# A change to a kernel

A Trainium2 kernel in Tile. Each change is traced through the code before it is run; then its result is given, and at the end why.

## The inputs

From the reference program:

~~~python
D_MODEL = 1024
BATCH = 1
SEQ = 256
DEPTH = 2
GRID_W = 64
CTX_LEN = 256
EPS = 1e-6
CONV_WIDTH = 512
CONV_K = 3
DA_HEADS = 4
DA_HEAD_DIM = 64
DA_V_DIM = 2 * DA_HEAD_DIM
DA_WIDTH = DA_HEADS * DA_V_DIM
EVEN_IN = 3 * CONV_WIDTH + 3 * DA_WIDTH
EVEN_MIX = CONV_WIDTH + DA_WIDTH
Q_BLOCK = 128
ROPE_BASE = 10000.0
LRU_WIDTH = 1024
LRU_BLOCKS = 8
LRU_BLOCK = LRU_WIDTH // LRU_BLOCKS
LRU_CONV_K = 4
LRU_C = 8.0
N_GROUPS = 4
EXPERTS_PER_GROUP = 4
N_EXPERTS = N_GROUPS * EXPERTS_PER_GROUP
D_EXPERT = 512
TOP_K = 2
N_EVEN = (DEPTH + 1) // 2
N_ODD = DEPTH // 2
kernel_name = "hybrid_conv_diffattn_rglru_hmoe_dit"
~~~

The reference program's inputs, by name, type and shape:

~~~text
x: float32 [1, 256, 1024]
c: float32 [1, 1024]
ctx: float32 [1, 256, 1024]
c_ctx: float32 [1024]
ada_w: float32 [2, 1024, 6144]
ada_b: float32 [2, 6144]
norm_mix: float32 [2, 1024]
norm_ffn: float32 [2, 1024]
ev_w_in: float32 [1, 1024, 3072]
ev_conv_w: float32 [1, 3, 512]
ev_conv_b: float32 [1, 512]
ev_q_norm: float32 [1, 64]
ev_k_norm: float32 [1, 64]
ev_lam_q1: float32 [1, 64]
ev_lam_k1: float32 [1, 64]
ev_lam_q2: float32 [1, 64]
ev_lam_k2: float32 [1, 64]
ev_sub_norm: float32 [1, 128]
ev_w_out: float32 [1, 1024, 1024]
od_w_in: float32 [1, 1024, 2048]
od_conv_w: float32 [1, 2, 4, 1024]
od_conv_b: float32 [1, 2, 1024]
od_w_a: float32 [1, 2, 8, 128, 128]
od_b_a: float32 [1, 2, 1024]
od_w_x: float32 [1, 2, 8, 128, 128]
od_b_x: float32 [1, 2, 1024]
od_lam: float32 [1, 2, 1024]
od_w_out: float32 [1, 1024, 1024]
moe_w_grp: float32 [2, 1024, 4]
moe_b_grp: float32 [2, 4]
moe_w_rt: float32 [2, 1024, 4, 4]
moe_b_rt: float32 [2, 4, 4]
moe_w_gate: float32 [2, 16, 1024, 512]
moe_w_up: float32 [2, 16, 1024, 512]
moe_w_down: float32 [2, 16, 512, 1024]
~~~

## The kernel

This version passes the check below. Parts that the changes do not touch are left out, as marked.

~~~python
import math
from collections import deque
from contextlib import ExitStack, nullcontext
import concourse.bass as bass
import concourse.tile as tile
from concourse import mybir
from concourse._compat import with_exitstack
F = mybir.dt.float32
R = mybir.dt.float32r
BF = mybir.dt.bfloat16
I32 = mybir.dt.int32
AF = mybir.ActivationFunctionType
ALU = mybir.AluOpType
AX = mybir.AxisListType.X
D = 1024
KD = 8
NT = 4
NU = 22
NP = 9
EPS = 1e-6
NE = 16
NL = 2
CAP0 = 128
CAP1 = 64
BIG = 4096
HEADS = 4
HD = 64
LAM0 = 0.8 - 0.6 * math.exp(-0.3 * 0)
@with_exitstack
def backbone(ctx: ExitStack, tc: tile.TileContext, a: dict, out: bass.AP):
    nc = tc.nc
    V, S, G, T = nc.vector, nc.scalar, nc.gpsimd, nc.tensor
    cst = ctx.enter_context(tc.tile_pool(name="cst", bufs=1))
    ps = ctx.enter_context(tc.tile_pool(name="ps", bufs=1, space=bass.MemoryType.PSUM))
    dr = ctx.enter_context(tc.tile_pool(name="dr", bufs=1, space=bass.MemoryType.DRAM))
    def view(t, shape, dt=F):
        n = math.prod(shape[1:])
        if dt != F:
            t = t.bitcast(dt)
        t = t[0:shape[0], 0:n]
        if len(shape) > 2:
            names = "abcd"[:len(shape) - 1]
            t = t.rearrange(f"p ({' '.join(names)}) -> p {' '.join(names)}", **dict(zip(names[1:], shape[2:])))
        return t
    class Ring:
        def __init__(self, pool, name, n, m):
            self.tiles = [pool.tile([128, m], F, name=f"{name}{i}") for i in range(n)]
            self.i = -1
        def next(self, shape, dt=F):
            self.i = (self.i + 1) % len(self.tiles)
            return view(self.tiles[self.i], shape, dt)
    zs_ring = Ring(ps, "bz", 4, 512)
    as_ring = Ring(ps, "ba", 4, 512)
    units = deque(range(NU))
    held = {}
    piece_turn = [0]
    def bank(shape, tag="a"):
        return (zs_ring if tag == "z" else as_ring).next(shape)
    def place(tag, n, shape, name, dt):
        m = n * 4 // mybir.dt.size(dt)
        return view(cst.tile([128, m], dt, name=name, tag=tag, bufs=1), shape)
    def piece(shape, name, dt=F):
        piece_turn[0] = (piece_turn[0] + 1) % NP
        return place(f"piece{piece_turn[0]}", 512, shape, name, dt)
    def unit(shape, name, dt=F):
        i = units.popleft()
        t = place(f"unit{i}", 2048, shape, name, dt)
        held[id(t)] = (t, i)
        return t
    def give(*vs):
        for v in vs:
            units.append(held.pop(id(v))[1])
    smalls = {}
    def small(shape, name, dt=F):
        key = (name, tuple(shape))
        if key not in smalls:
            smalls[key] = cst.tile(shape, dt, name=f"{name}_{len(smalls)}")
        return smalls[key]
    todo = deque()
    loaded = deque()
    ahead = [0]
    def load_ahead(n=None):
        if n is not None:
            ahead[0] = n
        while todo and todo[0] and len(loaded) < ahead[0] and units:
            key, shape, src = todo.popleft()
            w = unit(shape, "w")
            nc.sync.dma_start(w, src)
            loaded.append((key, w))
    def resume(n):
        assert todo.popleft() is None
        load_ahead(n)
    def wtile(key):
        if not loaded:
            load_ahead(1)
        k, w = loaded.popleft()
        assert k == key, (k, key)
        load_ahead()
        return w
    def used(*ws):
        give(*ws)
        load_ahead()
    turn = [0]
    def lo_engine():
        turn[0] += 1
        return G if turn[0] % 6 == 0 else V
    def split(hi, lo, src, eng=None, first=None):
        if first is None:
            S.activation(hi, src, AF.Copy)
        else:
            first.tensor_copy(hi, src)
        (eng or lo_engine()).tensor_sub(lo, src, hi.bitcast(F))
    def split_w(w, **engines):
        p = [unit(list(w.shape), "wsp", R) for _ in range(2)]
        c = w.shape[1] // 2
        for i in range(2):
            split(*[t[:, i * c:(i + 1) * c] for t in p], w[:, i * c:(i + 1) * c], **engines)
        used(w)
        return p
    final = [None]
    def mm3(o, l, r, start, stop):
        T.matmul(o, l[0], r[0], start=start, stop=False)
        T.matmul(o, l[0], r[1], start=False, stop=False)
        final[0] = T.matmul(o, l[1], r[0], start=False, stop=stop)
    def part(t, k):
        return [h[k // 4][:, k % 4] for h in t]
    def tokens_by(actT, key, nb):
        o = [bank([128, 512], "z") for _ in range(nb)]
        for k0 in range(0, KD, 4):
            p = split_w(wtile((*key, k0)))
            for kk in range(4):
                k = k0 + kk
                at = part(actT, k)
                for b in range(nb):
                    mm3(o[b], [t[:, b * 128:(b + 1) * 128] for t in at], [t[:, kk] for t in p], k == 0, k == KD - 1)
            give(*p)
        return o
    def split_cols(w, m, eng=None):
        p = unit([128, 2, KD, 128], "wsp", R)
        for k0 in (0, 4):
            split(p[:, 0, k0:k0 + 4], p[:, 1, k0:k0 + 4], w[:, k0:k0 + 4, m * 128:(m + 1) * 128], eng)
        return p
    def rows_by(actT, key, cols, between=lambda: None):
        w = wtile(key)
        o = None
        for m in range(2):
            p = split_cols(w, m)
            if m == 1:
                used(w)
            if m * cols % 512 == 0:
                o = bank([128, 512], "z")
            r = o[:, m * cols % 512:m * cols % 512 + cols]
            for k in range(KD):
                mm3(r, [p[:, i, k] for i in range(2)], [t[:, 0:cols] for t in part(actT, k)], k == 0, k == KD - 1)
                if k == 3:
                    between()
            give(p)
            between()
            yield r
    evict_turn = [0]
    def evict(dst, src):
        evict_turn[0] += 1
        if evict_turn[0] % 2:
            S.activation(dst, src, AF.Copy)
        else:
            V.tensor_copy(dst, src)
    pi = piece([128, 128], "pi", I32)
    G.iota(pi, pattern=[[1, 128]], base=0, channel_multiplier=-1)
    ident = cst.tile([128, 128], F, name="ident")
    V.tensor_scalar(ident, pi, 0.0, None, op0=ALU.is_equal)
    before = cst.tile([128, 128], BF, name="before")
    V.tensor_scalar(before, pi, 0.0, None, op0=ALU.is_gt)
    ones_bf = cst.tile([128, 128], BF, name="ones_bf")
    V.memset(ones_bf, 1.0)
    io16 = cst.tile([128, 16], F, name="io16")
    G.iota(io16, pattern=[[1, 16]], base=0, channel_multiplier=0, allow_small_or_imprecise_dtypes=True)
    slot0 = cst.tile([128, 128], F, name="slot0")
    G.iota(slot0, pattern=[[1, 128]], base=0, channel_multiplier=0, allow_small_or_imprecise_dtypes=True)
    slot1 = cst.tile([128, 2, 64], F, name="slot1")
    G.iota(slot1, pattern=[[BIG, 2], [1, 64]], base=0, channel_multiplier=0, allow_small_or_imprecise_dtypes=True)
    fld = cst.tile([128, 2, NT, 3], F, name="fld")
    tok = cst.tile([128, NT], F, name="tok")
    G.iota(tok, pattern=[[128, NT]], base=-BIG, channel_multiplier=1, allow_small_or_imprecise_dtypes=True)
    for i in range(2):
        V.tensor_copy(fld[:, i, :, 0], tok)
        V.tensor_scalar(fld[:, i, :, 1], tok, float(512 * i), None, op0=ALU.add)
    xt = {}
    def load_x(s):
        n = ("x", "ctx")[s]
        xt[s] = unit([128, 2, D], "x" + n)
        nc.sync.dma_start(xt[s], a[n].rearrange("o (b p) d -> p (o b) d", p=128))
    def xb(b):
        return xt[b // 2][:, b % 2]
    cT = cst.tile([128, KD, 2], F, name="cT")
    nc.sync.dma_start(cT, a["cT"])
    normT = cst.tile([128, 2, KD], F, name="normT")
    nc.sync.dma_start(normT, a["normT"])
    def w_ada(l, g):
        todo.extend((("ada", l, g, k), [128, 2048], a["ada_w"][l, k * 128:(k + 1) * 128, g * 2048:(g + 1) * 2048])
                    for k in range(KD))
    def w_half(key, src):
        todo.extend(((*key, k0), [128, 4, 512], src[:, k0:k0 + 4]) for k0 in (0, 4))
    def w_rows(key, src):
        todo.append((key, [128, KD, 256], src))
    def w_first(l, es):
        for n in ("wg", "wu"):
            for k0 in (0, 4):
                todo.extend(((n, l, e, k0), [128, 4, 512], a[n][l, e][:, k0:k0 + 4]) for e in es)
    def w_second(l, es):
        for h in range(2):
            todo.extend((("wd", l, e, h), [128, 4, 512], a["wd"][l, e, h]) for e in es)
# ... lines 212 to 239 left out
    for e in range(0, NE, 2):
        if e < NE - 2:
            w_first(1, [e + 2, e + 3])
        w_second(1, [e, e + 1])
    load_ahead(2)
    load_x(0)
    load_ahead(4)
    load_x(1)
    load_ahead(7)
    def constants():
        r = {}
        def load(n, shape, src, t=None):
            r[n] = cst.tile(shape, F, name=n) if t is None else view(t, shape)
            G.dma_start(r[n], src)
        def rows(n, m):
            return bass.AP(tensor=a[n].tensor, offset=a[n].offset, ap=[[0, 128], [1, m]])
        t = unit([128, 8, 256], "ev")
        q = t[:, 4]
        load("rope", [128, 2, 2, HD], a["rope"], t[:, 0])
        load("lamv", [128, 4, HD], rows("lamv", 4 * HD), t[:, 1])
        r["ev"] = t
        load("qkg", [128, 2, HD], rows("qkg", 2 * HD), q)
        load("subT", [128, 1], a["subT"])
        load("ecw", [128, 4, 4], a["ecw"])
        load("ocw", [128, 2, KD, 8], a["ocw"])
        load("wr", [128, 2, KD, 20], a["wr"])
        load("br", [128, 2, 20], rows("br", 40))
        return r
    sT = cst.tile([128, KD, 32], F, name="sT")
    V.memset(sT, 0.0)
    S.activation(sT[:, :, 0:2], cT, AF.Silu)
    scales, rows = {}, {}
    vectors = cst.tile([128, 512], F, name="vectors")
    V.memset(vectors, 0.0)
    def ada(l, g, tag="z"):
        m = bank([128, 512], tag)
        r = vectors
        for s in range(2):
            G.dma_start(r[s::32], a["ada_b"][l, g * 2048:(g + 1) * 2048].rearrange("(j c) -> j c", j=4))
        if g == 2:
            gains = piece([64, 512], "gains")
            V.memset(gains, 0.0)
            for s in range(2):
                G.dma_start(gains[s::32], a["norm_ffn"][l].rearrange("(j c) -> j c", j=2))
        for k in range(KD):
            w = wtile(("ada", l, g, k))
            for j in range(4):
                T.matmul(m[32 * j:32 * j + 32], sT[:, k], w[:, j * 512:(j + 1) * 512],
                         start=(k == 0), stop=(k == KD - 1), tile_position=(0, 32 * j))
            used(w)
            if k < KD - 1:
                yield
        V.tensor_add(r, m, r)
        if g == 2:
            V.scalar_tensor_tensor(r[0:64], r[0:64], 1.0, gains, op0=ALU.add, op1=ALU.mult)
        if g:
            rows[l, g] = dr.tile([2, 4, 512], F, name=f"rows{l}{g}")
            for s in range(2):
                nc.sync.dma_start(rows[l, g][s], r[s::32])
        yield
    def run(steps):
        for _ in steps:
            pass
    def mixer_scales(l):
        p = bank([128, 4, 128])
        for c in range(4):
            T.transpose(p[:, c], vectors[:, c * 128:(c + 1) * 128], ident)
        A = cst.tile([128, 2, KD], F, name=f"A{l}")
        B = cst.tile([128, 2, KD], F, name=f"B{l}")
        for s in range(2):
            for h in range(2):
                V.tensor_copy(B[:, s, 4 * h:4 * h + 4], p[:, :, 32 * h + s])
                V.scalar_tensor_tensor(A[:, s, 4 * h:4 * h + 4], p[:, :, 64 + 32 * h + s], 1.0,
                                       normT[:, l, 4 * h:4 * h + 4], op0=ALU.add, op1=ALU.mult)
        scales[l] = A, B
    def row_tile(t, l, v, s):
        src = rows[l, v // 2][s, 2 * (v % 2):2 * (v % 2) + 2]
        nc.sync.dma_start(t, bass.AP(tensor=src.tensor, offset=src.offset, ap=[[0, 128], [1, D]]))
    def gate_rows(l, v, ns):
        t = unit([128, 2, D], "gates")
        for s in range(ns):
            row_tile(t[:, s], l, v, s)
        return t
    warmed = small([128, 1], "warmed")
    def warm(f, after):
        with tc.issue_after(after.ins):
            S.activation(warmed, ident[:, 0:1], f)
    def rsqrt(dst, ss, n, shape, tag=""):
        v = small(shape, "rs_v" + tag)
        V.tensor_scalar(v, ss, 1.0 / n, EPS, op0=ALU.mult, op1=ALU.add)
        y = small(shape, "rs_y" + tag)
        S.activation(y, v, AF.Sqrt)
        V.reciprocal(y, y)
        t = small(shape, "rs_t" + tag)
        V.tensor_mul(t, y, y)
        V.tensor_mul(t, t, v)
        V.tensor_scalar(t, t, -0.5, 1.5, op0=ALU.mult, op1=ALU.add)
        V.tensor_mul(dst, y, t)
    def normed_T(l, ready=lambda s: None):
        if l == 0:
            tiles = [[unit([128, 4, 512], "hT", R) for _ in range(2)] for _ in range(2)]
            hT = [[[t[:, :, s * 256:(s + 1) * 256] for t in h] for h in tiles] for s in range(2)]
        else:
            tiles = [[unit([128, KD, 256], "hT", R) for _ in range(2)] for _ in range(2)]
            whole = unit([128, KD, 256], "hw")
            hT = [[[t[:, 0:4], t[:, 4:8]] for t in pair] for pair in tiles]
        ss = small([128, NT], "ss")
        AB = scales[l]
        for s in range(2):
            ready(s)
            for b in (2 * s, 2 * s + 1):
                S.activation(piece([128, D], "sq", BF), xb(b), AF.Square, accum_out=ss[:, b:b + 1])
            r = small([128, 2], f"rstd{s}")
            rsqrt(r, ss[:, 2 * s:2 * s + 2], float(D), [128, 2], f"x{s}")
            xn = unit([128, 2, D], "xn")
            for b in range(2):
                V.tensor_scalar(xn[:, b], xb(2 * s + b), r[:, b:b + 1], None, op0=ALU.mult)
            if l == 0 or s == 1:
                give(xt[s])
            for k in range(0, KD, 2):
                p = bank([128, 2, 256])
                for i in range(2):
                    for b in range(2):
                        T.transpose(p[:, i, b * 128:(b + 1) * 128], xn[:, b, (k + i) * 128:(k + i + 1) * 128], ident)
                h = whole[:, k:k + 2] if l and not s else piece([128, 2, 256], "hk")
                A, B = [[t[:, s, k + i:k + i + 1] for i in range(2)] for t in AB]
                V.tensor_scalar(h[:, 0], p[:, 0], A[0], B[0], op0=ALU.mult, op1=ALU.add)
                S.activation(h[:, 1], p[:, 1], AF.Identity, scale=A[1], bias=B[1])
                split(*[t[k // 4][:, k % 4:k % 4 + 2] for t in hT[s]], h)
            give(xn)
        return tiles if l == 0 else (tiles, hT, whole)
    def add_gated(b, h, y, g):
        hs = slice(h * 512, (h + 1) * 512)
        t = piece([128, 512], "gy")
        V.tensor_mul(t, y, g[:, hs])
        V.tensor_add(xb(b)[:, hs], xb(b)[:, hs], t)
    def out_proj(mixT, key, nb, gates):
        for h in range(2):
            ws = [split_w(wtile((key, h, k0))) for k0 in (0, 4)]
            for b in range(nb):
                y = bank([128, 512], "z")
                for k in range(KD):
                    mm3(y, [t[:, b * 128:(b + 1) * 128] for t in part(mixT, k)],
                        [t[:, k % 4] for t in ws[k // 4]], k == 0, k == KD - 1)
                add_gated(b, h, y, gates[:, b // 2])
            give(*ws[0], *ws[1])
    def even_mixer():
        lam = small([128, 4], "lam")
        pr = piece([128, HD], "lpr")
        for i in range(2):
            V.scalar_tensor_tensor(pr, lamv[:, 2 * i], 1.0, lamv[:, 2 * i + 1], op0=ALU.mult, op1=ALU.mult,
                                   accum_out=lam[:, i:i + 1])
        S.activation(lam[:, 0:2], lam[:, 0:2], AF.Exp)
        V.tensor_sub(lam[:, 2:3], lam[:, 0:1], lam[:, 1:2])
        V.tensor_scalar(lam[:, 3:4], lam[:, 2:3], LAM0, -1.0, op0=ALU.add, op1=ALU.mult)
        gs = small([128, 1], "gs")
        V.tensor_scalar(gs, subT, 1.0 - LAM0, None, op0=ALU.mult)
        cg, sg = [view(consts["ev"][:, 2 + i], [128, 2, 2, HD]) for i in range(2)]
        for t in range(2):
            gb = qkg[:, t:t + 1, :].to_broadcast([128, 2, HD])
            V.tensor_mul(cg[:, t], rope[:, 0], gb)
            V.tensor_mul(sg[:, t, :, 0:32], rope[:, 1, :, 0:32], qkg[:, t:t + 1, 32:64].to_broadcast([128, 2, 32]))
            V.tensor_mul(sg[:, t, :, 32:64], rope[:, 1, :, 32:64], qkg[:, t:t + 1, 0:32].to_broadcast([128, 2, 32]))
        load_ahead(5)
        hT = normed_T(0)
        def heads(t, banks):
            raw = unit([128, NT, 512], "raw")
            ss = small([128, NT, 8], "qss")
            for b, p in enumerate(banks):
                S.activation(raw[:, b], p, AF.Copy)
                sq = piece([128, 512], "qsq")
                G.tensor_mul(sq, raw[:, b], raw[:, b])
                V.tensor_reduce(ss[:, b], sq.rearrange("p (g d) -> p g d", d=HD), axis=AX, op=ALU.add)
            r = small([128, NT, 8], "qr")
            rsqrt(r, ss, float(HD), [128, NT, 8], "q")
            for b in range(NT):
                rb = r[:, b, :, None].to_broadcast([128, 8, HD])
                rw = raw[:, b].rearrange("p (g d) -> p g d", d=HD)
                t1 = piece([128, 8, HD], "r1")
                if b < 2:
                    t2 = piece([128, 8, 2, 32], "r2")
                    V.tensor_mul(t1, rw, cg[:, t, b:b + 1].to_broadcast([128, 8, HD]))
                    for i in range(2):
                        G.tensor_mul(t2[:, :, i], rw[:, :, 32 * (1 - i):32 * (2 - i)],
                                     sg[:, t, b][:, None, 32 * i:32 * i + 32].to_broadcast([128, 8, 32]))
                    V.tensor_add(t1, t1, t2.rearrange("p g i d -> p g (i d)"))
                else:
                    G.tensor_mul(t1, rw, qkg[:, t:t + 1].to_broadcast([128, 8, HD]))
                V.tensor_mul(rw, t1, rb)
            return raw
        def headsT(raw):
            tT = unit([128, HEADS, 512], "qT")
            for h in range(HEADS):
                p = bank([128, 512])
                for b in range(NT):
                    T.transpose(p[:, b * 128:(b + 1) * 128], raw[:, b, h * 128:(h + 1) * 128], ident)
                evict(tT[:, h], p)
            give(raw)
            return tT
        qraw = heads(0, tokens_by(hT, ("q",), NT))
        kraw = heads(1, tokens_by(hT, ("k",), NT))
        give(consts["ev"])
        qT = headsT(qraw)
        v = unit([128, NT, 512], "v")
        for b, p in enumerate(tokens_by(hT, ("v",), NT)):
            evict(v[:, b], p)
        kT = headsT(kraw)
        outa = unit([128, 4, 512], "outa")
        ob = unit([128, NT, 512], "ob")
        def scores(h, b):
            nk = 512 if b < 2 else 256
            k0 = 512 - nk
            e = [piece([128, 512], "e") for _ in range(2)]
            mx = small([128, 8], f"mx{(h * NT + b) % 4}")
            sp = [bank([128, 512]) for _ in range(2)]
            for m in range(2):
                T.matmul(sp[m][:, 0:nk], qT[64 * m:64 * m + 64, h, b * 128:(b + 1) * 128],
                         kT[64 * m:64 * m + 64, h, k0:512], start=True, stop=True)
            for m in range(2):
                V.tensor_reduce(mx[:, m:m + 1], sp[m][:, 0:nk], axis=AX, op=ALU.max)
# ... lines 460 to 467 left out
        def values(st):
            h, b, nk, e, mx, (p, o) = st
            k0 = 512 - nk
            for c in range(nk // 128):
                T.transpose(p[:, c * 128:(c + 1) * 128], e[:, c * 128:(c + 1) * 128], ident)
            wT = piece([128, 512], "wT")
            S.activation(wT[:, 0:nk], p[:, 0:nk], AF.Copy)
            for c in range(nk // 128):
                T.matmul(o[:, 0:128], wT[:, c * 128:(c + 1) * 128], v[:, k0 // 128 + c, h * 128:(h + 1) * 128],
                         start=(c == 0), stop=(c == nk // 128 - 1))
            V.tensor_scalar(ob[:, b, h * 128:(h + 1) * 128], o[:, 0:128], mx[:, 6:7], None, op0=ALU.mult)
        def attention():
            st = None
            for h in range(HEADS):
                for b in range(NT):
                    nx = scores(h, b)
                    if st is not None:
                        values(st)
                    st = nx
                    yield
            values(st)
            yield
        att = attention()
        it = (o for i in range(6) for o in rows_by(hT, ("conv", i), 512, lambda: next(att, None)))
        for m in range(4):
            o = next(it)
            cx = piece([128, 512], "cx")
            S.activation(cx, o, AF.Copy)
            o = next(it)
            t = piece([128, 2, 256], "ct")
            V.tensor_mul(t, o.rearrange("p (s n) -> p s n", s=2), cx.rearrange("p (s n) -> p s n", s=2))
            y = piece([128, 2, 256], "cy")
            V.tensor_scalar(y, t, ecw[:, m, 1:2], ecw[:, m, 3:4], op0=ALU.mult, op1=ALU.add)
            V.scalar_tensor_tensor(y[:, :, 1:256], t[:, :, 0:255], ecw[:, m, 0:1], y[:, :, 1:256],
                                   op0=ALU.mult, op1=ALU.add)
            V.scalar_tensor_tensor(y[:, :, 0:255], t[:, :, 1:256], ecw[:, m, 2:3], y[:, :, 0:255],
                                   op0=ALU.mult, op1=ALU.add)
            V.tensor_mul(outa[:, m], next(it), y.rearrange("p s n -> p (s n)"))
            if m in (1, 2):
                run(ada(0, m))
        next(it, None)
        run(ada(1, 0))
        mixer_scales(1)
        run(att)
        give(*hT[0], *hT[1], qT, kT, v)
        mixT = [[unit([128, 4, 512], "mixT", R) for _ in range(2)] for _ in range(2)]
        for m in range(4):
            split(*part(mixT, m), outa[:, m])
        ss = small([128, NT, 4], "oss")
        for b in range(NT):
            sq = piece([128, 512], "osq")
            G.tensor_mul(sq, ob[:, b], ob[:, b])
            V.tensor_reduce(ss[:, b], sq.rearrange("p (g d) -> p g d", d=128), axis=AX, op=ALU.add)
        r = small([128, NT, 4], "orr")
        rsqrt(r, ss, 128.0, [128, NT, 4], "o")
        for b in range(NT):
            o = ob[:, b].rearrange("p (g d) -> p g d", d=128)
            V.tensor_mul(o, o, r[:, b, :, None].to_broadcast([128, 4, 128]))
        for h in range(HEADS):
            p = bank([128, 512])
            for b in range(NT):
                T.transpose(p[:, b * 128:(b + 1) * 128], ob[:, b, h * 128:(h + 1) * 128], ident)
            hi, lo = part(mixT, 4 + h)
            S.activation(hi, p, AF.Copy, scale=gs)
            V.scalar_tensor_tensor(lo, p, gs, hi.bitcast(F), op0=ALU.mult, op1=ALU.subtract)
        give(outa, ob)
        return mixT
    def moe_rows(l, ns):
        AB = []
        for s in range(ns):
            t = unit([128, 2, D], "AB")
            row_tile(t[:, 0], l, 4, s)
            row_tile(t[:, 1], l, 3, s)
            AB.append(t)
        return AB
    def moe_norm(l, nb, AB, fill=lambda: None):
        h2, ts = [], []
        lg = small([128, nb, 20], "lg")
        ss = small([128, NT], "ss2")
        def norm(b):
            if b % 2 == 0:
                ts.append(unit([128, 2, D], "h2"))
            j = piece([128, D], "sq", BF)
            S.activation(j, xb(b), AF.Square, accum_out=ss[:, b:b + 1])
            r = small([128, 1], f"rstd{b}")
            rsqrt(r, ss[:, b:b + 1], float(D), [128, 1], f"m{b}")
            h = ts[b // 2][:, b % 2]
            V.scalar_tensor_tensor(h, xb(b), r, AB[b // 2][:, 0], op0=ALU.mult, op1=ALU.mult)
            V.tensor_add(h, h, AB[b // 2][:, 1])
            h2.append(h)
        def logits(b):
            lp = bank([128, 20])
            for c0 in (0, 4):
                p = bank([128, 4, 128])
                for c in range(4):
                    T.transpose(p[:, c], h2[b][:, (c0 + c) * 128:(c0 + c + 1) * 128], ident)
                hT = piece([128, 4, 128], "h2T")
                evict(hT, p)
                for c in range(4):
                    T.matmul(lp, hT[:, c], wr[:, l, c0 + c], start=(c0 + c == 0), stop=(c0 + c == KD - 1))
            V.tensor_add(lg[:, b], lp, br[:, l])
        for b in range(nb):
            norm(b)
            if b:
                logits(b - 1)
            fill()
        logits(nb - 1)
        give(*AB)
        return h2, ts, lg
    def first_max(e, nb, oh, f, tag):
        m = small([128, nb], "fm_m" + tag)
        V.tensor_reduce(m, e, axis=AX, op=ALU.max)
        V.tensor_tensor(oh, e, m[:, :, None].to_broadcast([128, nb, 4]), op=ALU.is_lt)
        io4 = io16[:, None, 0:4].to_broadcast([128, nb, 4])
        V.scalar_tensor_tensor(oh, oh, 64.0, io4, op0=ALU.mult, op1=ALU.add)
        V.tensor_reduce(f, oh, axis=AX, op=ALU.min)
        V.tensor_tensor(oh, io4, f[:, :, None].to_broadcast([128, nb, 4]), op=ALU.is_equal)
        return m
    def route(nb, lg, cap):
# ... lines 587 to 593 left out
        V.tensor_reduce(psel, gx, axis=AX, op=ALU.add)
# ... lines 595 to 599 left out
        V.tensor_reduce(es, et, axis=AX, op=ALU.add)
# ... lines 601 to 612 left out
        V.tensor_add(Mb, oh[:, 0], oh[:, 1])
        pp = bank([128, nb + 1, 16])
        for b in range(nb + 1):
            for c in range(min(b + 1, nb)):
                T.matmul(pp[:, b], before if c == b else ones_bf, Mb[:, c], start=(c == 0), stop=(c == min(b, nb - 1)))
        pos = small([128, 2, nb], "pos")
        tmp = piece([128, 2, nb, 16], "rtmp")
        V.tensor_mul(tmp, oh, pp[:, None, 0:nb].to_broadcast([128, 2, nb, 16]))
        V.tensor_reduce(pos, tmp, axis=AX, op=ALU.add)
        w = small([128, 2, nb], "wsel")
        d = small([128, nb], "wd")
# ... lines 624 to 626 left out
        V.tensor_scalar(dn, d, 1.0, None, op0=ALU.add)
# ... lines 628 to 631 left out
        V.scalar_tensor_tensor(key, gf[:, None].to_broadcast([128, 2, nb]), 4.0, ef, op0=ALU.mult, op1=ALU.add)
        V.scalar_tensor_tensor(key, key, float(BIG), pos, op0=ALU.mult, op1=ALU.add)
        mc = small([128, 1], "mc")
        V.tensor_reduce(mc, pp[:, nb], axis=AX, op=ALU.max)
        over = small([128, 4], "over")
        V.tensor_scalar(over, slot0[:, 0:4], 128.0, float(cap), op0=ALU.mult, op1=ALU.add)
        V.tensor_scalar(over, over, mc, None, op0=ALU.is_lt)
        nr = small([128, 1], "nr")
        V.tensor_reduce(nr, over, axis=AX, op=ALU.add)
        nri = small([128, 1], "nri", I32)
        V.tensor_copy(nri, nr)
        return oh, pos, key, w, nri
    def put_parts(dst, p):
        if isinstance(dst, tuple):
            S.activation(dst[0], p, AF.Copy)
            V.tensor_sub(dst[1], p, dst[0].bitcast(F))
        else:
            evict(dst, p)
    def sliced(dst, c):
        return tuple(d[:, c] for d in dst) if isinstance(dst, tuple) else dst[:, c]
    def transposed(dst, src, nk):
        n = min(nk, 4)
        for c0 in range(0, nk, n):
            p = bank([128, n, 128])
            for c in range(n):
                T.transpose(p[:, c], src[:, (c0 + c) * 128:(c0 + c + 1) * 128], ident)
            put_parts(sliced(dst, slice(c0, c0 + n)), p)
        return dst
    def slots_by(actT, srcs, nk, done=used):
        o = bank([128, 512])
        n = 128 // len(srcs)
        for k0 in range(0, nk, 4):
            ws = [get(k0) for get in srcs]
            for k in range(4):
                for i, w in enumerate(ws):
                    T.matmul(o[i * n:(i + 1) * n], actT[:, k0 + k, i * n:(i + 1) * n], w[:, k],
                             start=(k0 + k == 0), stop=(k0 + k == nk - 1))
            done(*ws)
        return o
    silu = [None]
    def act_of(gp, up, gate=None):
        s = piece([128, 512], "silu")
        silu[0] = S.activation(s, gp, AF.Silu)
        t = piece([128, 512], "act")
        if gate is None:
            V.tensor_mul(t, up, s)
        else:
            V.scalar_tensor_tensor(t, up, gate, s, op0=ALU.mult, op1=ALU.mult)
        return t
    def down(t, y, srcs, done=used):
        actT = transposed(piece([128, 4, 128], "actT"), t, 4)
        for h in range(2):
            evict(y[:, h * 512:(h + 1) * 512], slots_by(actT, [s[h] for s in srcs], 4, done))
    def wget(n, l, e):
        return lambda k0: wtile((n, l, e, k0))
    def dget(l, e):
        return [lambda k0, h=h: wtile(("wd", l, e, h)) for h in range(2)]
    def slots_of(key, w, nb, target, off):
        Sl = piece([128, nb, 128], "Sl")
        Sw = piece([128, nb, 128], "Sw")
        ts = piece([128, 4, 128], "St")
        for b in range(nb):
            t = ts[:, b]
            V.tensor_scalar(Sl[:, b], target, key[:, 0, b:b + 1], off, op0=ALU.subtract, op1=ALU.is_equal)
            V.tensor_scalar(t, target, key[:, 1, b:b + 1], off, op0=ALU.subtract, op1=ALU.is_equal)
            V.tensor_scalar(Sw[:, b], Sl[:, b], w[:, 0, b:b + 1], None, op0=ALU.mult)
            V.scalar_tensor_tensor(Sw[:, b], t, w[:, 1, b:b + 1], Sw[:, b], op0=ALU.mult, op1=ALU.add)
            V.tensor_add(Sl[:, b], Sl[:, b], t)
        return Sl, Sw
    def gather_slots(hgT, h2, Sl):
        for c0 in range(0, KD, 4):
            p = bank([128, 4, 128])
            for c in range(4):
                k = c0 + c
                for b, h in enumerate(h2):
                    T.matmul(p[:, c], h[:, k * 128:(k + 1) * 128], Sl[:, b], start=(b == 0), stop=(b == len(h2) - 1))
            put_parts(sliced(hgT, slice(c0, c0 + 4)), p)
    def spill_rounds(l, cap, h2, key, w, nri, hy, buf, z=None):
        n = nc.values_load(nri[0:1, 0:1], min_val=0, max_val=4, skip_runtime_bounds_check_because="a sum of four compares")
        nb = len(h2)
        def keep(*ws):
            pass
        with tc.If(n > 0):
            more = unit([128, 2, D], "buf")
            buf = [view(t.rearrange("p a b -> p (a b)"), [128, 4, 512]) for t in (buf, more)]
            gates = gate_rows(l, 5, nb // 2)
            wide = unit([128, 2, D], "SwT") if nb == NT else gates
            SwT = view(wide[:, 1], [128, nb, 128])
            hgT, y = hy[:, 0].rearrange("p (k n) -> p k n", k=KD), hy[:, 1]
            turn = [0]
            if z is not None:
                V.memset(y, 0.0)
                for b in range(2 * NT):
                    G.dma_start(z[b * 128:(b + 1) * 128], y)
            cur = small([128, 128], "cur")
            V.tensor_scalar(cur, slot0, float(cap), None, op0=ALU.add)
            with tc.For_i(0, n, 1):
                with tc.For_i(0, NE, 1) as e:
                    def dyn(src):
                        def get(k0):
                            turn[0] += 1
                            t = buf[turn[0] % 2]
                            nc.sync.dma_start(t, src.rearrange("o p k f -> (o p) k f")[:, k0:k0 + 4])
                            return t
                        return get
                    Sl, Sw = slots_of(key, w, nb, cur, 0.0)
                    transposed(SwT, Sw.rearrange("p b n -> p (b n)"), nb)
                    gather_slots(hgT, h2, Sl)
                    t = act_of(*[slots_by(hgT, [dyn(a[m][l, bass.ds(e, 1)])], KD, keep) for m in ("wg", "wu")])
                    down(t, y, [[dyn(a["wd"][l, bass.ds(e, 1), h]) for h in range(2)]], keep)
                    for b in range(nb):
                        for h in range(2):
                            o = bank([128, 512])
                            T.matmul(o, SwT[:, b], y[:, h * 512:(h + 1) * 512], start=True, stop=True)
                            add_gated(b, h, o, gates[:, b // 2])
                    V.tensor_scalar(cur, cur, float(BIG), None, op0=ALU.add)
                V.tensor_scalar(cur, cur, 128.0 - NE * BIG, None, op0=ALU.add)
            give(more, gates, *([wide] if nb == NT else []))
    def moe0(AB):
        steps = ada(1, 1)
        h2, ts, lg = moe_norm(0, NT, AB, lambda: [next(steps, None) for _ in range(2)])
        load_ahead(12)
        h2d = dr.tile([NT * 128, D], F, name="h2d")
        for b in range(NT):
            nc.sync.dma_start(h2d[b * 128:(b + 1) * 128], h2[b])
        hg = unit([128, 2, D], "hg")
        G.memset(hg, 0.0)
        oh, pos, key, w, nri = route(NT, lg, CAP0)
        V.tensor_copy(fld[:, :, :, 2], w)
        of = piece([128, 2 * NT, NE, 3], "of")
        V.tensor_mul(of, oh.rearrange("p i b e -> p (i b) e")[:, :, :, None].to_broadcast([128, 2 * NT, NE, 3]),
                     fld.rearrange("p i b f -> p (i b) f")[:, :, None, :].to_broadcast([128, 2 * NT, NE, 3]))
        tp = bank([128, NE, 3])
        for i in range(2):
            at = piece([128, NT, 128], "at")
            for b in range(NT):
                V.tensor_scalar(at[:, b], slot0, pos[:, i, b:b + 1], None, op0=ALU.is_equal)
                T.matmul(tp.rearrange("p e f -> p (e f)"), at[:, b], of[:, i * NT + b].rearrange("p e f -> p (e f)"),
                         start=(i + b == 0), stop=(i == 1 and b == NT - 1))
        tid = small([128, NE, 2], "tid", I32)
        V.tensor_scalar(tid, tp[:, :, 0:2], float(BIG), None, op0=ALU.add)
        last = small([128, NL, NT], "last")
        for j in range(NL):
            V.tensor_scalar(last[:, j], slot0[:, 0:NT], -128.0, float(BIG), op0=ALU.mult, op1=ALU.add)
            V.tensor_scalar(last[:, j], last[:, j], tp[:, NE - NL + j, 0:1], None, op0=ALU.add)
        tg = small([128, NE], "tg")
        V.tensor_copy(tg, tp[:, :, 2])
        z = dr.tile([2 * NT * 128, D], F, name="z")
# ... lines 780 to 782 left out
        def put(e, i):
            st = G.indirect_dma_start(
                out=z, out_offset=bass.IndirectOffsetOnAxis(ap=tid[:, e, 1:2], axis=0),
                in_=ys[:, i], in_offset=None, bounds_check=2 * NT * 128 - 1, oob_is_err=False)
            for q in puts:
                tc.declare_no_dep(st.ins, q.ins, reason="rows of other tokens")
            puts.append(st)
        def fetch(e):
            G.indirect_dma_start(out=hg[:, e % 2], out_offset=None, in_=h2d,
                                 in_offset=bass.IndirectOffsetOnAxis(ap=tid[:, e, 0:1], axis=0),
                                 bounds_check=NT * 128 - 1, oob_is_err=False)
        own = piece([128, NT, 128], "own")
        ot = piece([128, NT, 128], "ot")
# ... lines 796 to 799 left out
        def first(e):
            hgT = unit([128, 2, KD, 128], "hgT", R)
            parts = (hgT[:, 0], hgT[:, 1])
            if e == 0:
                gather_slots(parts, h2, own)
                give(*ts)
            else:
                transposed(parts, hg[:, e % 2], KD)
            hT = [[hgT[:, i, 0:4], hgT[:, i, 4:8]] for i in range(2)]
            o = [tokens_by(hT, (n, 0, e), 1)[0] for n in ("wg", "wu")]
            give(hgT)
            return act_of(*o, tg[:, e:e + 1])
        def second(e, t):
            at = (piece([128, 4, 128], "actT", R), piece([128, 4, 128], "actT", R))
            transposed(at, t, 4)
            for h in range(2):
                p = split_w(wtile(("wd", 0, e, h)))
                o = bank([128, 512])
                for k in range(4):
                    mm3(o, [a[:, k] for a in at], [a[:, k] for a in p], k == 0, k == 3)
                give(*p)
                hs = slice(h * 512, (h + 1) * 512)
                if e < NE - NL:
                    evict(ys[:, e % 2, hs], o)
                else:
                    y = yl[e - NE + NL]
                    put_parts((y[:, 0, hs], y[:, 1, hs]), o)
        V.memset(ys[:, 1], 0.0)
        for j in range(NL):
            put(NE - NL + j, 1)
        for e in range(1, 3):
            fetch(e)
        t = first(0)
        load_ahead(9)
        yl = []
        for e in range(NE):
            t2 = first(e + 1) if e + 1 < NE else None
            if e < NE - 3:
                fetch(e + 3)
            second(e, t)
            t = t2
            if e < NE - NL:
                put(e, e % 2)
            if e == NE - NL - 1:
                yl = [unit([128, 2, D], "yl", R) for _ in range(NL)]
        warm(AF.Sqrt, silu[0])
        give(hg, ys)
        gates = gate_rows(0, 5, 2)
        own = unit([128, NL, NT, 128], "own", R)
# ... lines 849 to 861 left out
        def ready(s):
            for b in (2 * s, 2 * s + 1):
                for h in range(2):
                    p = bank([128, 512], "az"[s])
                    for n in range(2 * NL):
                        T.matmul(p, own[:, n // 2, b], yl[n // 2][:, n % 2, h * 512:(h + 1) * 512],
                                 start=(n == 0), stop=(n == 2 * NL - 1))
                    add_gated(b, h, p, gates[:, s])
            if s == 1:
                give(gates, own, *yl)
        return ready
    def moe1(AB):
        nb = 2
        load_ahead(13)
        h2, ts, lg = moe_norm(1, nb, AB)
        oh, pos, key, w, nri = route(nb, lg, CAP1)
# ... lines 878 to 880 left out
        hgTs = hgTs.rearrange("p i (k n) -> p i k n", k=KD)
        SwTs = view(ys[:, 1], [128, 2, nb, 128])
        acc = [[bank([128, 512], "z") for _ in range(2)] for _ in range(nb)]
        def first(pr):
            e = 2 * pr
            Sl, Sw = slots_of(key, w, nb, slot1.rearrange("p a b -> p (a b)"), -float(e * BIG))
            hgT = hgTs[:, pr % 2]
            gather_slots(hgT, h2, Sl)
            SwT = transposed(SwTs[:, pr % 2], Sw.rearrange("p b n -> p (b n)"), nb)
            return SwT, act_of(*[slots_by(hgT, [wget(n, 1, e + i) for i in range(2)], KD) for n in ("wg", "wu")])
        def second(pr, st):
            e = 2 * pr
            SwT, t = st
            y = ys[:, 0]
            down(t, y, [dget(1, e + i) for i in range(2)])
            for b in range(nb):
                for h in range(2):
                    T.matmul(acc[b][h], SwT[:, b], y[:, h * 512:(h + 1) * 512], start=(pr == 0), stop=(pr == 7))
        st = first(0)
        for pr in range(NE // 2):
            st2 = first(pr + 1) if pr < 7 else None
            second(pr, st)
            st = st2
# ... lines 904 to 907 left out
    def decay_rates():
        cl = cst.tile([128, 2, KD, 4], F, name="cl")
# ... lines 910 to 912 left out
        V.tensor_scalar(t1, lam, 0.0, 2.0, op0=ALU.min, op1=ALU.mult)
        V.tensor_sub(t1, t1, lam)
        S.activation(t1, t1, AF.Exp)
        V.tensor_scalar(t2, t1, 2.0, None, op0=ALU.add)
# ... lines 917 to 926 left out
        V.scalar_tensor_tensor(t0, t3, 2.0, t0, op0=ALU.mult, op1=ALU.add)
        V.tensor_scalar(t1, t0, -8.0, None, op0=ALU.mult)
        V.tensor_scalar(t2, t0, 8.0, None, op0=ALU.mult)
        return cl
    def odd_mixer(ready):
# ... lines 932 to 934 left out
        give(w)
        load_ahead(5)
        tiles, hT, whole = normed_T(1, ready)
        load_ahead(2)
        wax = []
        items = [(way, d) for way in range(2) for d in range(2)]
        us, st, H = {}, {}, {}
        last = []
        def table(*args, **kw):
            with tc.issue_after(last.pop().ins) if last else nullcontext():
                last.append(S.activation(*args, **kw))
        def z(i):
# ... lines 947 to 949 left out
            if i == 0:
                ps = wz
            else:
                w = wtile(("u", i))
                ps = [split_cols(w, m) for m in range(2)]
                used(w)
            o = [bank([128, 2, 256], "z") for _ in range(2)]
            for m, s in ((0, 0), (1, 0), (0, 1), (1, 1)) if i == 0 else ((0, 0), (0, 1), (1, 0), (1, 1)):
                for k in range(KD):
                    mm3(o[m][:, s], [ps[m][:, n, k] for n in range(2)], part(hT[s], k), k == 0, k == KD - 1)
# ... lines 960 to 963 left out
        def conv(i):
            uc = unit([128, 4, 512], "uc")
            for n, (way, d) in enumerate(items):
# ... lines 967 to 971 left out
                for j in range(4):
                    tap = ocw[:, way, f, (j if way else 3 - j):(j if way else 3 - j) + 1]
                    if j == 0:
                        G.tensor_scalar(c, src, tap, ocw[:, way, f, 4:5], op0=ALU.mult, op1=ALU.add)
                    else:
                        V.scalar_tensor_tensor(c[:, :, j:256], src[:, :, 0:256 - j], tap, c[:, :, j:256],
                                               op0=ALU.mult, op1=ALU.add)
# ... lines 979 to 981 left out
        def gate(i):
            uc = st[i][0]
            rr = unit([128, 4, 512], "rr")
            st[i].append(rr)
            for n, (way, d) in enumerate(items):
                f = 2 * i + d
                ii = piece([128, 512], "ii")
                for g, (dst, bi) in enumerate(((rr[:, n], 5), (ii, 6))):
                    p = bank([128, 512])
                    T.matmul(p, wax[g][:, way, f], uc[:, n], start=True, stop=True)
                    table(dst, p, AF.Sigmoid, bias=ocw[:, way, f, bi:bi + 1])
                G.tensor_mul(uc[:, n], uc[:, n], ii)
        def factors(pair):
            for i in pair:
                st[i].append(unit([128, 4, 512], "b"))
# ... lines 997 to 1023 left out
        def yrows(i):
            w = wtile(("y", i))
            o = bank([128, 2, 256], "z")
            for m in range(2):
                for k in range(KD):
                    T.matmul(o[:, m], w[:, k, m * 128:(m + 1) * 128], whole[:, k], start=(k == 0), stop=(k == KD - 1))
                ys.append(o[:, m])
            used(w)
        def gelu(fs):
            for f in fs:
                table(gy[:, f], ys[f], AF.Gelu_apprx_tanh)
# ... lines 1035 to 1060 left out
        def mix(fs):
            gelu(fs)
            for d in fs:
                V.tensor_mul(gy[:, d], gy[:, d], H[d])
                split(*part(mixT, d), gy[:, d])
        def outs(k0, order):
            ws = [split_w(wtile(("od_out", h, k0)), first=None if k0 else V) for h in range(2)]
            for h, b in order:
                for k in range(k0, k0 + 4):
                    mm3(y[b][h], [t[:, b * 128:(b + 1) * 128] for t in part(mixT, k)],
                        [t[:, k % 4] for t in ws[h]], k == 0, k == KD - 1)
            give(*ws[0], *ws[1])
# ... lines 1073 to 1080 left out
        AB = moe_rows(1, 1)
# ... lines 1082 to 1089 left out
    steps = ada(0, 0)
    run(steps)
    mixer_scales(0)
    consts = constants()
# ... lines 1094 to 1100 left out
    AB = moe_rows(0, 2)
# ... lines 1102 to 1106 left out
_OUTS = [((1, 256, 1024), "float32")]
def _layout(i):
    import numpy as np
    def kp(w):
        *lead, n, f = w.shape
        w = w.reshape(*lead, n // 128, 128, f)
        return np.swapaxes(w, -3, -2)
    def halves(w):
        w = kp(w)
        return np.moveaxis(w.reshape(*w.shape[:-1], 2, 512), -2, -4)
    def vec(v):
        v = v.reshape(*v.shape[:-1], v.shape[-1] // 128, 128)
        return np.moveaxis(v, -1, 0)
# ... lines 1120 to 1154 left out
def kernel(**inputs):
# ... lines 1156 to 1162 left out
    for name, v in _layout({k: _np.asarray(v) for k, v in inputs.items()}).items():
        v = _np.ascontiguousarray(v)
        arrays[f"in_{name}_dram"] = v
        args[name] = nc.dram_tensor(f"in_{name}_dram", v.shape, _mybir.dt.from_np(v.dtype), kind="ExternalInput").ap()
    shape, dtype = _OUTS[0]
    out = nc.dram_tensor("out_0_dram", shape, _mybir.dt.from_np(_np.dtype(dtype)), kind="ExternalOutput").ap()
# ... lines 1169 to 1173 left out
~~~

## The check

Each version is built for the chip and then run in the instruction-level simulator with its race detector on. The run must end, and the outputs must be finite and agree with the reference within bounds. A version can fail by a data race, a semaphore race, a deadlock, NaN or inf, wrong values, a read of memory that it has not written, or a refusal by the build. The simulator fills memory that was never written with NaN and refuses most reads of bytes that still belong to an earlier tile. Tile gives a tile its slot at its first write; tiles of one tag take their slots in the order in which the code first writes them, while other ready work may be reordered; a deadlock over slots is found when the kernel is built. The race detector takes semaphore waits and drains, with what follows from them, as order. Queue order serves between TensorE's matmuls and transposes, except in the row-tile case below; on another engine it does not order a compute instruction's write after an earlier compute instruction's read, whatever the distance. It also counts as data races, when nothing orders them, two engines on one PSUM bank and 32-partition quadrant, reads included; two matmuls from different row tiles of one tiling mode into one bank and quadrant; and two Pool instructions in which different Q7 cores both read or both write the same 16 partitions, the cores being counted from each operand's start partition. A wait on an engine's compute instruction covers its earlier compute instructions. Most reads of SBUF or PSUM bytes last written under another tensor's name are refused, padding included.

## Change 1, to the kernel above

~~~diff
--- before.py
+++ after.py
@@ -15,8 +15,8 @@
 D = 1024
 KD = 8
 NT = 4
-NU = 22
-NP = 9
+NU = 23
+NP = 7
 EPS = 1e-6
 NE = 16
 NL = 2
@@ -177,7 +177,9 @@
     slot0 = cst.tile([128, 128], F, name="slot0")
     G.iota(slot0, pattern=[[1, 128]], base=0, channel_multiplier=0, allow_small_or_imprecise_dtypes=True)
     slot1 = cst.tile([128, 2, 64], F, name="slot1")
-    G.iota(slot1, pattern=[[BIG, 2], [1, 64]], base=0, channel_multiplier=0, allow_small_or_imprecise_dtypes=True)
+    def set_slot1():
+        G.iota(slot1, pattern=[[BIG, 2], [1, 64]], base=0, channel_multiplier=0, allow_small_or_imprecise_dtypes=True)
+    set_slot1()
     fld = cst.tile([128, 2, NT, 3], F, name="fld")
     tok = cst.tile([128, NT], F, name="tok")
     G.iota(tok, pattern=[[128, NT]], base=-BIG, channel_multiplier=1, allow_small_or_imprecise_dtypes=True)
@@ -269,19 +271,24 @@
     V.memset(sT, 0.0)
     S.activation(sT[:, :, 0:2], cT, AF.Silu)
     scales, rows = {}, {}
-    vectors = cst.tile([128, 512], F, name="vectors")
-    V.memset(vectors, 0.0)
-    def ada(l, g, tag="z"):
-        m = bank([128, 512], tag)
-        r = vectors
-        for s in range(2):
-            G.dma_start(r[s::32], a["ada_b"][l, g * 2048:(g + 1) * 2048].rearrange("(j c) -> j c", j=4))
-        if g == 2:
+    vectors = [None]
+    def ada(l, g, late=False):
+        m = bank([128, 512], "z")
+        def biases():
+            r = piece([128, 512], "vectors")
+            V.memset(r, 0.0)
+            for s in range(2):
+                G.dma_start(r[s::32], a["ada_b"][l, g * 2048:(g + 1) * 2048].rearrange("(j c) -> j c", j=4))
+            if g != 2:
+                return r, None
             gains = piece([64, 512], "gains")
             V.memset(gains, 0.0)
             for s in range(2):
                 G.dma_start(gains[s::32], a["norm_ffn"][l].rearrange("(j c) -> j c", j=2))
+            return r, gains
         for k in range(KD):
+            if k == (KD - 1 if late else 0):
+                r, gains = biases()
             w = wtile(("ada", l, g, k))
             for j in range(4):
                 T.matmul(m[32 * j:32 * j + 32], sT[:, k], w[:, j * 512:(j + 1) * 512],
@@ -292,6 +299,7 @@
         V.tensor_add(r, m, r)
         if g == 2:
             V.scalar_tensor_tensor(r[0:64], r[0:64], 1.0, gains, op0=ALU.add, op1=ALU.mult)
+        vectors[0] = r
         if g:
             rows[l, g] = dr.tile([2, 4, 512], F, name=f"rows{l}{g}")
             for s in range(2):
@@ -303,7 +311,7 @@
     def mixer_scales(l):
         p = bank([128, 4, 128])
         for c in range(4):
-            T.transpose(p[:, c], vectors[:, c * 128:(c + 1) * 128], ident)
+            T.transpose(p[:, c], vectors[0][:, c * 128:(c + 1) * 128], ident)
         A = cst.tile([128, 2, KD], F, name=f"A{l}")
         B = cst.tile([128, 2, KD], F, name=f"B{l}")
         for s in range(2):
@@ -324,13 +332,11 @@
     def warm(f, after):
         with tc.issue_after(after.ins):
             S.activation(warmed, ident[:, 0:1], f)
-    def rsqrt(dst, ss, n, shape, tag=""):
-        v = small(shape, "rs_v" + tag)
+    def rsqrt(dst, ss, n, shape, tag="", tmp=None):
+        v, y, t = tmp or [small(shape, "rs_" + i + tag) for i in "vyt"]
         V.tensor_scalar(v, ss, 1.0 / n, EPS, op0=ALU.mult, op1=ALU.add)
-        y = small(shape, "rs_y" + tag)
         S.activation(y, v, AF.Sqrt)
         V.reciprocal(y, y)
-        t = small(shape, "rs_t" + tag)
         V.tensor_mul(t, y, y)
         V.tensor_mul(t, t, v)
         V.tensor_scalar(t, t, -0.5, 1.5, op0=ALU.mult, op1=ALU.add)
@@ -404,14 +410,13 @@
         hT = normed_T(0)
         def heads(t, banks):
             raw = unit([128, NT, 512], "raw")
-            ss = small([128, NT, 8], "qss")
+            ss, r, *tmp = [view(consts["ev"][:, 5], [128, 5, NT, 8])[:, i] for i in range(5)]
             for b, p in enumerate(banks):
                 S.activation(raw[:, b], p, AF.Copy)
                 sq = piece([128, 512], "qsq")
                 G.tensor_mul(sq, raw[:, b], raw[:, b])
                 V.tensor_reduce(ss[:, b], sq.rearrange("p (g d) -> p g d", d=HD), axis=AX, op=ALU.add)
-            r = small([128, NT, 8], "qr")
-            rsqrt(r, ss, float(HD), [128, NT, 8], "q")
+            rsqrt(r, ss, float(HD), [128, NT, 8], tmp=tmp)
             for b in range(NT):
                 rb = r[:, b, :, None].to_broadcast([128, 8, HD])
                 rw = raw[:, b].rearrange("p (g d) -> p g d", d=HD)
@@ -687,8 +692,11 @@
     def dget(l, e):
         return [lambda k0, h=h: wtile(("wd", l, e, h)) for h in range(2)]
     def slots_of(key, w, nb, target, off):
-        Sl = piece([128, nb, 128], "Sl")
-        Sw = piece([128, nb, 128], "Sw")
+        if nb == 2:
+            both = piece([128, 2, nb, 128], "S")
+            Sl, Sw = both[:, 0], both[:, 1]
+        else:
+            Sl, Sw = [piece([128, nb, 128], "S") for _ in range(2)]
         ts = piece([128, 4, 128], "St")
         for b in range(nb):
             t = ts[:, b]
@@ -723,7 +731,7 @@
                 V.memset(y, 0.0)
                 for b in range(2 * NT):
                     G.dma_start(z[b * 128:(b + 1) * 128], y)
-            cur = small([128, 128], "cur")
+            cur = slot1.rearrange("p a b -> p (a b)")
             V.tensor_scalar(cur, slot0, float(cap), None, op0=ALU.add)
             with tc.For_i(0, n, 1):
                 with tc.For_i(0, NE, 1) as e:
@@ -746,9 +754,10 @@
                             add_gated(b, h, o, gates[:, b // 2])
                     V.tensor_scalar(cur, cur, float(BIG), None, op0=ALU.add)
                 V.tensor_scalar(cur, cur, 128.0 - NE * BIG, None, op0=ALU.add)
+            set_slot1()
             give(more, gates, *([wide] if nb == NT else []))
     def moe0(AB):
-        steps = ada(1, 1)
+        steps = ada(1, 1, True)
         h2, ts, lg = moe_norm(0, NT, AB, lambda: [next(steps, None) for _ in range(2)])
         load_ahead(12)
         h2d = dr.tile([NT * 128, D], F, name="h2d")
~~~

### Trace

1. The diff in order.
 - `NU = 23`, `NP = 7`: one more 8192-byte `unit` tag, two fewer 2048-byte `piece` tags.
 - `set_slot1()`: the same Pool iota on `slot1`, now callable again.
 - `ada`: `vectors` becomes a `piece` per call, bias loads move into `biases()`, a `late` flag delays them to k = 7, and the bank tag is always "z".
 - `vectors[0] = r`, read by `mixer_scales`.
 - `rsqrt`: optional `tmp` tiles.
 - `heads`: `ss`, `r` and the temporaries become slices of `consts["ev"][:, 5]`.
 - `slots_of`: one piece for both matrices when nb = 2.
 - `spill_rounds`: `cur` becomes `slot1`, restored by `set_slot1()` at the end.
 - `moe0`: `ada(1, 1, True)`.

2. Space. Growth is 8192 − 4096 (pieces) − 2048 (`vectors`) − 640 (five 128-byte `heads` smalls) − 512 (`cur`) = +896 bytes per partition. The full total needs smalls and tiles from left-out lines (route, decay_rates), so it cannot be formed. Units and pieces come to 188416 + 14336 = 202752 of about 212992 bytes, which does not by itself overflow.

3. `vectors` as a piece. Does every byte get written before `T.transpose(p[:, c], vectors[0][...])` reads 128 partitions? `V.memset(r, 0.0)` covers [128, 512], then the DMAs fill `r[s::32]`, then `V.tensor_add(r, m, r)` rewrites all of it. `m` is written over all four 32-row groups because `sT` has 32 columns, 30 of them zero. `run(ada(1, 0))` is followed directly by `mixer_scales(1)`, with no piece taken between. Closed for the printed calls; the call for (1, 2) is in left-out lines.

4. `late`. In `moe_norm`, `fill` runs four times with two `next` each, 8 in all. The generator yields after k = 0..6 and once at the end, also 8. At the eighth `next`, k = 7 calls `biases()`, runs the last matmuls, the add and the stores to `rows[1, 1]`. `r` is bound before use, and its piece lives only within that step. No fault.

5. `heads` scratch. `consts["ev"]` is [128, 8, 256]. Slices 0 to 4 hold rope, lamv, cg, sg and qkg; slice 5 is free. Five blocks of 4 × 8 = 32 floats are 160 of 256. `ss, r, *tmp` leaves three for `v, y, t = tmp`. Each is written before it is read, and `give(consts["ev"])` comes after both calls. All operands are SBUF fp32 on V and S. Legal.

6. `slots_of` with nb = 2: 2 × 2 × 128 = 512 floats fill one piece exactly, and `both[:, 0]`, `both[:, 1]` keep the shapes. For the printed `first`/`second` of moe1: `act` of pair 0 at q, then S, St, silu, act at q+1..q+4, then `actT` at q+5; from pair 1 on the `actT` of the pair before comes first, at q+1, so `actT` is at q+6 at most. The reads of `act` end before q+7 is written. Fits in seven.

7. `slot1` as `cur`. The layer-0 spill overwrites it, and `set_slot1()` stands inside the same `If`, after the loops, so both branches leave `slot1` with the iota values before moe1 reads it. A Pool write after V accesses of the same tile is tracked by the framework. Closes.

8. `NP = 7` and lifetimes. `piece` takes tag `piece{(turn) % 7}` with `bufs=1`, and each call makes a new tile. Two calls exactly 7 apart share one slot. The later tile's first write needs the earlier tile's release, which needs all the earlier tile's accessors. Does any piece stay live across seven calls?

9. The even mixer interleaves attention with the conv rows. `rows_by` calls `between()` at `if k == 3` and again after `give(p)`, so each `next(it)` advances `att` by two steps. A step after the first and before the 17th, the last, runs `scores` (`e = [piece(...) for _ in range(2)]`) and `values` (`wT = piece(...)`): 3 pieces per step, 6 per `next(it)` that advances two such steps.

10. Could left-out lines of `scores` (460 to 467) add pieces and alter this count? In the passing kernel with nine tags, one extra per step would put `t` at distance 8 + 1 = 9 from `cx`, a collision by the same reasoning. So the working kernel speaks against one extra per step there, and none is the likely count.

11. First trip, m = 0. The first `next(it)` runs step 1 (`scores` only, 2 pieces) and step 2 (3 pieces). Then `cx = piece(...)` gets turn q, and `S.activation(cx, o, AF.Copy)` writes it. The second `next(it)` runs steps 3 and 4: turns q+1 to q+6. Then `t = piece([128, 2, 256], "ct")` gets q+7, which is q modulo 7: the tag of `cx`. With nine tags it was a different tag.

12. The next line is `V.tensor_mul(t, o.rearrange(...), cx.rearrange(...))`. It is the first write of `t` and also a reader of `cx`. `t` can take its slot only once `cx` is released, and `cx` can be released only once this instruction has run. The instruction waits on itself. `t` is a new tile from `place`, not a view of `cx`, so an in-place update does not rescue it.

13. Is it conditional? `att` has 17 steps, and steps 3 and 4 fall at m = 0, so it is not exhausted. No runtime branch is involved. Reordering of other ready work cannot release `cx`, since the only remaining reader is the blocked instruction. m = 1 repeats the pattern with steps 9 and 10.

14. Neighbours, briefly. `cy` at q+8 is read after the third `next(it)`, at which point q+14 is the last taken, distance 6: it would fit. `e` of one step meets at most two outer pieces: `ct` and `cy` add two, and the two gathered by `ada(0, 2)` also two. Those fit.

15. Weighing. The printed bookkeeping of `ada`, `heads`, `slots_of` and `slot1` holds. The reduction from nine to seven tags puts `cx` and `ct` on one single-buffer slot across a single instruction that reads one and first-writes the other. That is certain on every schedule and is met when the kernel is built. A space refusal remains a lesser possibility, as the total is not fully visible. The forecast is a slot deadlock found at the build.

Verdict before the run: it deadlocks (chance of passing: 4 in 100).

### Result

The version deadlocked.

~~~text
DeadlockException: Deadlock detected!
Tile w_1795 (needed by I-1796, InstDMACopy from kernel.py::88) is waiting for a slot of tag 'unit19' of pool 'cst' (bufs=1); all of that tag's slots are held by hT_215.
Tile w_1803 (needed by I-1804, InstDMACopy from kernel.py::88) is waiting for a slot of tag 'unit1' of pool 'cst' (bufs=1); all of that tag's slots are held by qT_635.
Tile w_1451 (needed by I-1452, InstDMACopy from kernel.py::88) is waiting for a slot of tag 'unit17' of pool 'cst' (bufs=1); all of that tag's slots are held by w_796.
Tile w_1510 (needed by I-1511, InstDMACopy from kernel.py::88) is waiting for a slot of tag 'unit16' of pool 'cst' (bufs=1); all of that tag's slots are held by w_1253.
Tile w_1677 (needed by I-1678, InstDMACopy from kernel.py::88) is waiting for a slot of tag 'unit8' of pool 'cst' (bufs=1); all of that tag's slots are held by w_1271.
Tile wsp_1453 (needed by I-1454, InstActivation from kernel.py::109) is waiting for a slot of tag 'unit4' of pool 'cst' (bufs=1); all of that tag's slots are held by w_945.
Tile w_1299 (needed by I-1300, InstDMACopy from kernel.py::88) is waiting for a slot of tag 'unit10' of pool 'cst' (bufs=1); all of that tag's slots are held by wsp_1171.
Tile w_1498 (needed by I-1499, InstDMACopy from kernel.py::88) is waiting for a slot of tag 'unit9' of pool 'cst' (bufs=1); all of that tag's slots are held by w_1092.
Tile w_1504 (needed by I-1505, InstDMACopy from kernel.py::88) is waiting for a slot of tag 'unit7' of pool 'cst' (bufs=1); all of that tag's slots are held by w_1247.
Tile ct_939 (needed by I-940, InstTensorTensor from kernel.py::503) is waiting for a slot of tag 'piece6' of pool 'cst' (bufs=1); all of that tag's slots are held by cx_864.
Tile w_1516 (needed by I-1517, InstDMACopy from kernel.py::88) is waiting for a slot of tag 'unit14' of pool 'cst' (bufs=1); all of that tag's slots are held by w_1259.
[cut]
~~~

## Trying a fix

Steps 11 and 12 found it: `ct_939`, needed by I-940 at line 503, waits for `piece6`, held by `cx_864`. The other uncut lines concern units. The repair can remove that seven-call distance; `outa[:, m]`, unused until the trip's last multiply, can hold the copy without a piece.

~~~diff
--- before.py
+++ after.py
@@ -497,5 +497,5 @@
         for m in range(4):
             o = next(it)
-            cx = piece([128, 512], "cx")
+            cx = outa[:, m]
             S.activation(cx, o, AF.Copy)
             o = next(it)
~~~

The first write of `ct` no longer needs the release of a tile that the same instruction reads. `outa[:, m]` is rewritten only after that read, and no unit is added. `cy` still sees six later pieces; a `wT` seven calls after an `e` follows that tile's transposes. Pieces in left-out lines of `route` and the odd mixer and the changed unit rotation remain the risks. Chance of passing: 76 in 100.

The patched version passed the check.

The pass confirms that moving `cx` into `outa[:, m]` ends the slot cycle, and that the space total and the left-out piece users fit with `NP = 7`; the patched version was not run on a chip. The patch cures the fault for the check and keeps every line of the change. It gives up only that `outa` is first written earlier, holding its unit longer.

## Why change 1 failed

A tile gets its slot at its first write, and a single-buffer slot is freed only after the last use of the tile that holds it; a cycle over slots stops the build. The check's text gives the first and the last of these, and the message shows the slot held by the earlier tile. An instruction that reads the holder and first-writes its successor closes such a cycle alone. Nine tags protected these lines, since calls seven apart then had different tags.

On a chip. The build stops while the instructions are being ordered, so no program exists and nothing reaches a chip.

The trace in hindsight. The forecast was right and so was the cause. Steps 11 and 12 decided it. Step 10 rested on the left-out lines of `scores`; the shared tag in the message bears out its count. Step 13 holds for m = 1 too: three `next(it)` per m take six steps, so m = 1 has steps 7 and 8 before its `cx`, and 9 and 10 between its `cx` and its `ct`. Step 14 counts the two pieces of `ada(0, 2)` against the life of an `e`, but the 17 steps of `att` end in the third `next(it)` of m = 2, before that call; its conclusion is not affected. The failing build left step 6 open. The patched version, with the same constants, passed, so the memory suffices and the seven tags serve `moe1`.

To carry over. When a rotating set of single-buffer tags shrinks, count the calls between each tile and the last instruction that reads it, including those made by generators advanced in between. The smaller count is fatal where the earlier tile's last use depends on the first write of a later tile that takes its tag; one instruction that does both is the shortest case.
